# A change to a kernel

A Trainium2 kernel in Tile. Each change is traced through the code before it is run; then its result is given, and at the end why.

## The inputs

From the reference program:

~~~python
D_MODEL = 2048
BATCH = 1
SEQ = 256
DEPTH = 2
N_A_LAYERS = DEPTH // 2
N_B_LAYERS = DEPTH - N_A_LAYERS
MEM_LEN = 256
MEM_HEADS = 4
MEM_HEAD_DIM = 128
MEM_WIDTH = MEM_HEADS * MEM_HEAD_DIM
MIX_WIDTH = D_MODEL
POOL_WIDTH = MIX_WIDTH - MEM_WIDTH
POOL_WINDOWS = (2, 4, 8, 16)
N_POOL_GROUPS = len(POOL_WINDOWS)
POOL_GROUP = POOL_WIDTH // N_POOL_GROUPS
DIFF_HEAD_DIM = 64
DIFF_V_DIM = 2 * DIFF_HEAD_DIM
DIFF_HEADS = POOL_WIDTH // DIFF_V_DIM
DIFF_QK_WIDTH = DIFF_HEADS * DIFF_HEAD_DIM
DIFF_V_WIDTH = DIFF_HEADS * DIFF_V_DIM
KV_WIDTH = 2 * DIFF_QK_WIDTH + DIFF_V_WIDTH
ROPE_THETA = 500000.0
ROPE_DIM = DIFF_HEAD_DIM // 4
D_FF = 4 * D_MODEL
Q_BLOCK = 128
EPS = 1e-6
NEG_INF = -1e30
kernel_name = 'yoco_pool_diffattn_memory_hybrid'
_drawn_inputs = setup_inputs
def setup_inputs(seed: int = 0) -> dict:
    key = jax.random.key(seed)
    ks = jax.random.split(key, 20)
    f32 = jnp.float32
    def nrm(k, shape, scale):
        return jax.random.normal(k, shape, f32) * scale
    def gain(k, shape, noise=0.02):
        return 1.0 + noise * jax.random.normal(k, shape, f32)
    return {
        'x': nrm(ks[0], (BATCH, SEQ, D_MODEL), 1.0),
        'mem': nrm(ks[1], (BATCH, MEM_LEN, D_MODEL), 1.0),
        'mix_norm': gain(ks[2], (DEPTH, D_MODEL)),
        'w_in': nrm(ks[3], (DEPTH, D_MODEL, MIX_WIDTH), D_MODEL ** -0.5),
        'w_out': nrm(ks[4], (DEPTH, MIX_WIDTH, D_MODEL), 0.5 * MIX_WIDTH ** -0.5),
        'mem_norm': gain(ks[5], (DEPTH, D_MODEL)),
        'w_mem_kv': nrm(ks[6], (DEPTH, D_MODEL, 2 * MEM_WIDTH), D_MODEL ** -0.5),
        'mem_q_norm': gain(ks[7], (DEPTH, MEM_HEAD_DIM)),
        'mem_k_norm': gain(ks[8], (DEPTH, MEM_HEAD_DIM)),
        'ffn_norm': gain(ks[9], (DEPTH, D_MODEL)),
        'w_ff1': nrm(ks[10], (DEPTH, D_MODEL, D_FF), D_MODEL ** -0.5),
        'w_ff2': nrm(ks[11], (DEPTH, D_FF, D_MODEL), 0.5 * D_FF ** -0.5),
        'pool_w': nrm(ks[12], (N_A_LAYERS, N_POOL_GROUPS, POOL_GROUP, POOL_GROUP), POOL_GROUP ** -0.5),
        'pool_scale': gain(ks[13], (N_A_LAYERS, POOL_WIDTH), 0.1),
        'kv_norm': gain(ks[14], (D_MODEL,)),
        'w_kv': nrm(ks[15], (D_MODEL, KV_WIDTH), D_MODEL ** -0.5),
        'k_norm': gain(ks[16], (DIFF_HEAD_DIM,)),
        'q_norm': gain(ks[17], (N_B_LAYERS, DIFF_HEAD_DIM)),
        'diff_lambda': nrm(ks[18], (N_B_LAYERS, 4, DIFF_HEAD_DIM), 0.1),
        'subln_norm': gain(ks[19], (N_B_LAYERS, DIFF_V_DIM)),
    }
def setup_inputs(seed=0):
    import zlib
    import numpy as np
    out = dict(_drawn_inputs(seed))
    spreads = {}
    factors = {'mix_norm': 6.318,
     'mem_norm': 8.0,
     'mem_q_norm': 8.0,
     'mem_k_norm': 8.0,
     'ffn_norm': 3.539,
     'kv_norm': 8.0,
     'k_norm': 8.0,
     'q_norm': 8.0,
     'subln_norm': 8.0}
    for name, (base, spread) in spreads.items():
        noise = np.random.default_rng([zlib.crc32(name.encode()), seed]).standard_normal(out[name].shape)
        drawn = base * np.exp(spread * noise) if base else spread * noise
        out[name] = __import__('jax').numpy.asarray(drawn.astype(out[name].dtype))
    for name, factor in factors.items():
        out[name] = (out[name] * factor).astype(out[name].dtype)
    return out
~~~

## The kernel

This version passes the check below. Parts that the changes do not touch are left out, as marked.

~~~python
import math
from contextlib import ExitStack
import numpy as np
import concourse.bass as bass
import concourse.tile as tile
from concourse import mybir
from concourse._compat import with_exitstack
F32 = mybir.dt.float32
F32R = mybir.dt.float32r
BF16 = mybir.dt.bfloat16
AF = mybir.ActivationFunctionType
ALU = mybir.AluOpType
AX = mybir.AxisListType
PSUM = bass.MemoryType.PSUM
P = 128
T = 256
NK = 16
HEADS = 12
EPS = 1e-6
LAM_INIT = 0.8 - 0.6 * math.exp(-0.3)
NH = 725
NBLK = 5796
# ... lines 23 to 32 stand in the diff
    def __init__(self, nc, wst, wpool):
        self.nc, self.wst, self.wpool = nc, wst, wpool
        self.order = []
        self.pos = 0
        self.loaded = 0
        self.raw = {}
        self.split = {}
        self.done = 0
    def load(self, upto):
        while self.loaded < min(upto, NH):
# ... lines 43 to 49 stand in the diff
        nq = NBLK // 4
        while self.done < min(q + 1 + self.AHEAD, nq):
            i = self.done
            self.load(i // 2 + 3)
            src = self.raw[i // 2][:, (i % 2) * 512 : (i % 2) * 512 + 512]
            hi = self.wpool.tile([P, 512], F32R, tag="hi", bufs=5, name=f"hi{i}")
            lo = self.wpool.tile([P, 512], F32R, tag="lo", bufs=5, name=f"lo{i}")
            self.nc.scalar.copy(hi, src)
            self.nc.vector.tensor_sub(lo, src, hi.bitcast(F32))
            self.split[i] = (hi, lo)
            if i % 2:
                del self.raw[i // 2]
            self.done += 1
    def block(self, what):
        q, j = divmod(self.pos, 4)
        self.fill(q)
        self.order.append(what)
        self.pos += 1
        hi, lo = self.split[q]
        s = slice(j * P, j * P + P)
        if j == 3:
            del self.split[q]
        return hi[:, s], lo[:, s]
    def wide(self, what):
        q, j = divmod(self.pos, 4)
        assert j == 0
        self.fill(q)
        self.order.append(what)
# ... lines 78 to 84 stand in the diff
    wp = ctx.enter_context(tc.tile_pool(name="wp", bufs=1))
    tp = ctx.enter_context(tc.tile_pool(name="tp", bufs=1))
    pp = ctx.enter_context(tc.tile_pool(name="pp", bufs=1, space=PSUM))
    nc.scalar.preload_act_table_set("natural_log_exp_and_others")
    feed = Feed(nc, wst, wp)
    pend = {}
    now = [0]
    def at(d, fn):
        pend.setdefault(now[0] + d, []).append(fn)
    def tick():
        now[0] += 1
        for fn in pend.pop(now[0], []):
            fn()
# ... lines 98 to 104 stand in the diff
    def stt(out, a, s, b, op0, op1, **kw):
# ... lines 106 to 118 stand in the diff
    ones_b = cp.tile([P, P], F32, name="ones_b")
    eps = cp.tile([P, 1], F32, name="eps")
    lnc = cp.tile([P, 1], F32, name="lnc")
    nc.vector.memset(ones_d, 1.0 / 2048)
    nc.vector.memset(eps, EPS)
    nc.vector.memset(lnc, LNC)
    nc.gpsimd.memset(ones_h, 1.0 / 128)
    nc.gpsimd.memset(ones_b, 0.0)
    nc.gpsimd.memset(ones_b[0:64, 0:64], 1.0 / 64)
    nc.gpsimd.memset(ones_b[64:128, 64:128], 1.0 / 64)
    def gcol(c):
        return param[:, c : c + 1]
    def rsqrt(out, mean):
        l = vt("rs_l")
        nc.scalar.activation(l, mean, AF.Ln, bias=eps)
        h = vt("rs_h")
        nc.scalar.activation(h, l, AF.Exp, bias=lnc, scale=-0.5)
        t = vt("rs_t")
        nc.scalar.activation(t, h, AF.Square)
# ... lines 138 to 143 stand in the diff
        nc.scalar.activation(dst[:, 0:T], src, AF.Copy, scale=g)
        stt(dst[:, T : 2 * T], src, g, dst[:, 0:T].bitcast(F32), ALU.mult, ALU.subtract)
    def split_plain(dst, src):
        nc.scalar.copy(dst[:, 0:T], src)
        nc.vector.tensor_sub(dst[:, T : 2 * T], src, dst[:, 0:T].bitcast(F32))
    def a_part(ps, w, l, n, ks, xs, first=True, last=True):
        for i, k in enumerate(ks):
            hi, lo = feed.block((w, l, k, n, 1))
            nc.tensor.matmul(ps, hi, xs[:, k, :], start=first and i == 0, stop=False)
            nc.tensor.matmul(
                ps[:, T : 2 * T], lo, xs[:, k, 0:T], start=False, stop=last and i == len(ks) - 1
            )
            if feed.pos % 4 == 0:
                tick()
    def c_tile(ps, w, l, n, ks, xs):
        for i, k in enumerate(ks):
            hi, lo = feed.block((w, l, k, n, 1))
            nc.tensor.matmul(ps[:, 0:T], hi, xs[:, k, 0:T], start=i == 0, stop=False)
            nc.tensor.matmul(ps[:, 0:T], hi, xs[:, k, T : 2 * T], start=False, stop=False)
# ... lines 163 to 187 stand in the diff
    def columns(name, bc):
        t = pp.tile([P, 512], F32, tag="t", bufs=1, name="tc_" + name)
        for i in range(2):
# ... lines 191 to 222 stand in the diff
        def turn():
            t4 = pp.tile([P, 2, T], F32, tag="t", bufs=1, name="mt")
            for mb in range(2):
                for t in range(2):
                    nc.tensor.transpose(
                        t4[:, mb, t * P : t * P + P], e[:, t, mb * P : mb * P + P], ident
                    )
            nc.scalar.copy(pT, t4)
        def pv():
            o = pp.tile([P, T], F32, tag="o", bufs=1, name="mo")
            for mb in range(2):
# ... lines 234 to 260 stand in the diff
        def up(q):
            z = sp.tile([P, NK, 512], F32R, tag=sz[q % 2], name=f"z{l}_{q}")
            zs[q] = z
            for i in range(NK):
# ... lines 265 to 279 stand in the diff
            for n in range(NK):
                ps = mmt("ff2")
                for i in range(NK):
                    hi, lo = feed.block(("w_ff2", l, q * NK + i, n, 1))
                    nc.tensor.matmul(ps, hi, z[:, i, :], start=i == 0, stop=False)
                    nc.tensor.matmul(
                        ps[:, T : 2 * T], lo, z[:, i, 0:T], start=False, stop=i == NK - 1
                    )
                    if feed.pos % 4 == 0:
                        tick()
                resid_add(ps, n)
                if done:
                    done(n)
# ... lines 293 to 299 left out
        return lambda done: down(3, done)
    big = sp.tile([P, 6144], F32, tag="big", name="big0")
# ... lines 302 to 306 left out
    mk = big[:, 3264:4288].rearrange("p (h t) -> p h t", h=4)
    ebuf = [
        big[:, 4288 + i * 512 : 4800 + i * 512].rearrange("p (a t) -> p a t", a=2) for i in range(2)
    ]
    pTb = big[:, 5312:5824].rearrange("p (a t) -> p a t", a=2)
    for u in ups:
# ... lines 313 to 376 stand in the diff
        up = ups[g % 2]
# ... lines 378 to 384 stand in the diff
            d = 1 << s
            lo = 2 * d - 1
            nxt = sbs[s % 2]
            nc.vector.tensor_add(nxt[:, :, lo:], cur[:, :, lo:], cur[:, :, lo - d : 272 - d])
            cur = nxt
        res = sbs[(g + 1) % 2][:, :, 16:]
        stt(res, cur[:, :, 16:], 1.0 / w, up[:, :, 16:], ALU.mult, ALU.subtract)
        inv = const[:, C_INV : C_INV + w].unsqueeze(1).to_broadcast([P, 3, w])
        nc.vector.tensor_mul(res[:, :, 0:w], cur[:, :, 16 : 16 + w], inv)
# ... lines 394 to 402 stand in the diff
                nc.tensor.matmul(ps[:, 0:T], hi, x_i[:, 0:T], start=i == 0, stop=False)
                nc.tensor.matmul(ps[:, 0:T], hi, x_i[:, T : 2 * T], start=False, stop=False)
# ... lines 405 to 412 stand in the diff
    group_u(1)
# ... lines 414 to 428 stand in the diff
    down(lambda n: resid_done(n, [(x_kv, G_KV), (x_mx, G_MIX + 16)]))
    kv = sp.tile([P, 6144], F32, tag="big", name="big1")
    kT = kv[:, 0:3072].rearrange("p (c t) -> p c t", c=12)
    vv = kv[:, 3072:6144].rearrange("p (a d) -> p a d", a=2)
    def rope_tables(g, scale):
        tabs = []
        for i, c in enumerate((C_COS, C_SIN)):
            t = cp.tile([P, T], F32, tag=f"rope{i}", name=f"rope{i}")
            nc.vector.tensor_scalar(
                out=t, in0=const[:, c : c + T], scalar1=gcol(g + i), scalar2=scale,
                op0=ALU.mult, op1=ALU.mult,
            )
# ... lines 441 to 447 stand in the diff
        nc.scalar.activation(sq, raw, AF.Square)
        sh = vt("qk_sh")
        nc.vector.stream_shuffle(sh, raw, swap)
        t1 = vt("qk_t1")
        nc.gpsimd.tensor_mul(t1, raw, tabs[0])
        nc.vector.tensor_mul(sh, sh, tabs[1])
        t3 = vt("qk_t3")
        nc.vector.tensor_add(t3, t1, sh)
        def stats():
            st = stat("st_qk")
            nc.tensor.matmul(st, ones_b, sq, start=True, stop=True)
            y = vt("qk_y")
            rsqrt(y, st)
            nc.vector.tensor_mul(dst, t3, y)
        at(lag, stats)
    mems1 = sp.tile([P, NK, 512], F32R, tag="S0", name="mems1")
    def mem_again(p):
        t = wp.tile([P, 4, T], F32, tag="raw", bufs=3, name="memraw1")
        nc.sync.dma_start(t, memT[:, 4 * p : 4 * p + 4, :])
        for k in range(4):
            at(
                6 + 2 * k,
# ... lines 470 to 491 stand in the diff
    mqg1 = mem_gain(1)
# ... lines 493 to 499 stand in the diff
    for t in range(2):
        nc.scalar.activation(mv1[:, t, :], ps[t], AF.Copy, scale=mem_c[0][:, t : t + 1])
    e1b = [att[:, 2048 + i * 512 : 2560 + i * 512].rearrange("p (m t) -> p m t", m=2) for i in range(2)]
    e0b = [att[:, 3072 + i * 256 : 3328 + i * 256].rearrange("p (m t) -> p m t", m=2) for i in range(2)]
    ab = [att[:, 3584 + i * 384 : 3968 + i * 384] for i in range(2)]
    aTb = [att[:, 4352 + i * 384 : 4736 + i * 384] for i in range(2)]
# ... lines 506 to 533 stand in the diff
            for m, q in enumerate((q1, q2)):
                kk = kT[hh : hh + 64, 6 * m + j, :]
                nc.tensor.matmul(s1[:, m, :], q[hh : hh + 64, P:T], kk, start=True, stop=False)
                nc.tensor.matmul(s1[:, m, P:T], idb, mkb, start=False, stop=True)
            for m, q in enumerate((q1, q2)):
# ... lines 539 to 556 stand in the diff
                stt(dst, e[:, 0, :], zr[:, 2 * i : 2 * i + 1], e[:, 1, :], ALU.mult, ALU.add)
        def turn():
            t3 = pp.tile([P, 384], F32, tag="t", bufs=1, name="dt")
            for i in range(3):
# ... lines 561 to 624 stand in the diff
    c = np.zeros((P, NCST), np.float32)
    c[:, C_ID : C_ID + P] = np.eye(P)
    c[:, C_MASK : C_MASK + P] = np.where(np.arange(P)[None, :] > np.arange(P)[:, None], -1e30, 0.0)
    pos = np.arange(T, dtype=np.float32)
    inv = np.float32(500000.0) ** (-(np.arange(8, dtype=np.float32) * np.float32(2.0)) / np.float32(16.0))
    ang = (pos[:, None] * inv[None, :].astype(np.float32)).astype(np.float32)
    cos, sin = np.cos(ang).T, np.sin(ang).T
# ... lines 632 to 639 left out
def _params(a):
    p = np.zeros((P, NPAR), np.float32)
    for l in range(2):
        p[:, G_MIX + 16 * l : G_MIX + 16 * l + 16] = a["mix_norm"][l].reshape(16, P).T
        p[:, G_MEM + 16 * l : G_MEM + 16 * l + 16] = a["mem_norm"][l].reshape(16, P).T
        p[:, G_FFN + 16 * l : G_FFN + 16 * l + 16] = a["ffn_norm"][l].reshape(16, P).T
        p[:, G_MQ + l] = a["mem_q_norm"][l]
        p[:, G_MK + l] = a["mem_k_norm"][l]
    p[:, G_KV : G_KV + 16] = a["kv_norm"].reshape(16, P).T
    p[:, G_PS : G_PS + 12] = a["pool_scale"][0].reshape(12, P).T
    turn = np.arange(64)
    turn[0:8], turn[8:16] = np.arange(8, 16), np.arange(0, 8)
    for c, g in ((G_QN, a["q_norm"][0]), (G_KN, a["k_norm"])):
        for b in (0, 64):
# ... lines 654 to 660 stand in the diff
    from concourse.bass_utils import run_bass_kernel_spmd as _run
    a = {k: np.asarray(v) for k, v in inputs.items()}
    def chunks(v):
        return np.ascontiguousarray(v.reshape(T, NK, P).transpose(2, 1, 0))
    arrays = {
# ... lines 666 to 671 stand in the diff
    args = [
        nc.dram_tensor(n, v.shape, mybir.dt.from_np(v.dtype), kind="ExternalInput").ap()
        for n, v in arrays.items()
    ]
    args.append(nc.dram_tensor("in_w", (NH, P, 1024), F32, kind="ExternalInput").ap())
    args.append(nc.dram_tensor("out_y", (P, NK, T), F32, kind="ExternalOutput").ap())
    with tile.TileContext(nc) as tc:
        order = trunk(tc, *args)
    w = np.zeros((NH, P, 1024), np.float32)
    mats = {n: a[n] for n in ("w_in", "w_out", "w_mem_kv", "w_ff1", "w_ff2")}
# ... lines 682 to 693 left out
~~~

## The check

Each version is built for the chip and then run in the instruction-level simulator with its race detector on. The run must end, and the outputs must be finite and agree with the reference within bounds. A version can fail by a data race, a semaphore race, a deadlock, NaN or inf, wrong values, a read of memory that it has not written, or a refusal by the build. The simulator fills memory that was never written with NaN and refuses most reads of bytes that still belong to an earlier tile. Tile gives a tile its slot at its first write; tiles of one tag take their slots in the order in which the code first writes them, while other ready work may be reordered; a deadlock over slots is found when the kernel is built.

## Change 1, to the kernel above

~~~diff
--- before.py
+++ after.py
@@ -23,10 +23,11 @@
 CN = 0.5 ** (1.0 / 3.0)
 LNC = math.log(CN)
 G_MIX, G_MEM, G_FFN, G_KV = 0, 32, 64, 96
-G_PS, G_MQ, G_MK, G_QN, G_KN, G_SUB, G_LAM = 112, 124, 126, 128, 130, 132, 133
-NPAR = G_LAM + 256
+G_PS, G_MQ, G_MK, G_QN, G_KN, G_SUB = 112, 124, 126, 128, 130, 132
+NPAR = 133
 C_ID, C_MASK, C_COS, C_SIN, C_INV = 0, 128, 256, 512, 768
 NCST = 784
+NLAM = 256
 WIN = (2, 4, 8, 16)
 class Feed:
     AHEAD = 4
@@ -43,7 +44,10 @@
             h = self.loaded
             n = min(1024, (NBLK - 8 * h) * P)
             t = self.wpool.tile([P, 1024], F32, tag="raw", bufs=3, name=f"raw{h}")
-            self.nc.sync.dma_start(t[:, :n], self.wst[h, :, :n])
+            step = 512 if h == 0 else 1024
+            for c in range(0, n, step):
+                m = min(step, n - c)
+                self.nc.sync.dma_start(t[:, c : c + m], self.wst[h, :, c : c + m])
             self.raw[h] = t
             self.loaded += 1
     def fill(self, q):
@@ -78,7 +82,7 @@
         self.pos += 4
         return self.split.pop(q)
 @with_exitstack
-def trunk(ctx: ExitStack, tc: tile.TileContext, xT, memT, par, cst, wst, yT):
+def trunk(ctx: ExitStack, tc: tile.TileContext, xT, memT, par, lam, cst, wst, yT):
     nc = tc.nc
     cp = ctx.enter_context(tc.tile_pool(name="cp", bufs=1))
     sp = ctx.enter_context(tc.tile_pool(name="sp", bufs=1))
@@ -98,7 +102,7 @@
     def flush():
         while pend:
             tick()
-    def vt(name, bufs=12):
+    def vt(name, bufs=9):
         return tp.tile([P, T], F32, tag="v", bufs=bufs, name=name)
     def mmt(name):
         return pp.tile([P, 512], F32, tag="mm", bufs=3, name=name)
@@ -106,13 +110,22 @@
         nc.vector.scalar_tensor_tensor(out=out, in0=a, scalar=s, in1=b, op0=op0, op1=op1, **kw)
     param = cp.tile([P, NPAR], F32, name="param")
     const = cp.tile([P, NCST], F32, name="const")
-    nc.gpsimd.dma_start(param, par)
-    memraw = sp.tile([P, 2 * NK, T], F32, tag="S1", name="memraw")
-    for p in range(4):
-        nc.sync.dma_start(memraw[:, 4 * p : 4 * p + 4, :], memT[:, 4 * p : 4 * p + 4, :])
-        feed.load(min(p + 1, 3))
+    lamt = cp.tile([P, NLAM], F32, name="lamt")
+    memraw = sp.tile([P, NK, T], F32, tag="S1", name="memraw")
+    resid = cp.tile([P, NK, T], F32, name="resid")
+    nc.sync.dma_start(param, par)
+    def load_mem(k, n):
+        nc.sync.dma_start(memraw[:, k : k + n, :], memT[:, k : k + n, :])
+    def load_x(k, n):
+        nc.sync.dma_start(resid[:, k : k + n, :], xT[:, k : k + n, :])
+    load_mem(0, 1)
+    feed.load(1)
+    load_mem(1, 2)
+    feed.load(2)
+    load_mem(3, 2)
+    feed.load(3)
     nc.gpsimd.dma_start(const, cst)
-    resid = cp.tile([P, NK, T], F32, name="resid")
+    nc.gpsimd.dma_start(lamt, lam)
     ident = const[:, C_ID : C_ID + P]
     ones_d = cp.tile([P, P], F32, name="ones_d")
     ones_h = cp.tile([P, P], F32, name="ones_h")
@@ -138,6 +151,14 @@
         t2 = vt("rs_t2")
         stt(t2, mean, EPS, t, ALU.add, ALU.mult)
         stt(out, t2, 3.0 * CN * CN, h, ALU.subtract, ALU.mult, reverse0=True)
+    def rsqrt_cols(out, v):
+        n = v.shape[-1]
+        w = [tp.tile([P, 8], F32, tag="w8", bufs=8, name="rc")[:, :n] for _ in range(4)]
+        nc.scalar.activation(w[0], v, AF.Ln)
+        nc.scalar.activation(w[1], w[0], AF.Exp, bias=lnc, scale=-0.5)
+        nc.vector.tensor_mul(w[2], w[1], w[1])
+        nc.vector.tensor_mul(w[3], w[2], v)
+        stt(out, w[3], 3.0 * CN * CN, w[1], ALU.subtract, ALU.mult, reverse0=True)
     def stat(name):
         return pp.tile([P, T], F32, tag="st", bufs=1, name=name)
     def split_gain(dst, src, g):
@@ -163,25 +184,21 @@
             nc.tensor.matmul(ps[:, 0:T], lo, xs[:, k, 0:T], start=False, stop=i == len(ks) - 1)
             if feed.pos % 4 == 0:
                 tick()
+    def wide_step(ps, what, xs, k):
+        hi, lo = feed.wide(what)
+        for t in range(2):
+            xh = xs[:, k, t * P : t * P + P]
+            xl = xs[:, k, T + t * P : T + t * P + P]
+            nc.tensor.matmul(ps[t], xl, hi, start=k == 0, stop=False)
+            nc.tensor.matmul(ps[t], xh, hi, start=False, stop=False)
+            nc.tensor.matmul(ps[t], xh, lo, start=False, stop=k == NK - 1)
+        tick()
     def b_tile(ps, w, l, c, xs):
         for k in range(NK):
-            hi, lo = feed.wide((w, l, k, c, 4))
-            for t in range(2):
-                xh = xs[:, k, t * P : t * P + P]
-                xl = xs[:, k, T + t * P : T + t * P + P]
-                nc.tensor.matmul(ps[t], xh, hi, start=k == 0, stop=False)
-                nc.tensor.matmul(ps[t], xl, hi, start=False, stop=False)
-                nc.tensor.matmul(ps[t], xh, lo, start=False, stop=k == NK - 1)
-            tick()
-    def sum_squares_piece(src, scratch, out):
-        nc.scalar.activation(scratch, src, AF.Square)
-        nc.vector.tensor_reduce(
-            out=out, in_=scratch.rearrange("p k t -> p t k"), axis=AX.X, op=ALU.add
-        )
-    def rstd_from(name, parts):
+            wide_step(ps, (w, l, k, c, 4), xs, k)
+    def rstd_from(name):
         st = stat("st_" + name)
-        for i, a in enumerate(parts):
-            nc.tensor.matmul(st, ones_d, a, start=i == 0, stop=i == len(parts) - 1)
+        nc.tensor.matmul(st, ones_d, acc[name], start=True, stop=True)
         r = cp.tile([P, T], F32, tag="r_" + name, name="r_" + name)
         rsqrt(r, st)
         return r
@@ -191,32 +208,52 @@
             nc.tensor.transpose(t[:, i * P : i * P + P], bc[:, i * P : i * P + P], ident)
         col = cp.tile([P, 2], F32, tag="c_" + name, name="c_" + name)
         nc.vector.tensor_copy(col, t.rearrange("p (a b) -> p a b", b=P)[:, 0:2, 0])
-        return col
-    def mem_norm(src, r, gain, dst):
-        raw = vt("mn_raw")
-        nc.vector.tensor_mul(raw, src, r)
+        col2 = cp.tile([P, 2], F32, tag="d_" + name, name="d_" + name)
+        nc.vector.tensor_mul(col2, col, col)
+        return col, col2
+    def mem_norm(src, r, gain, dst, lag=2):
+        nc.vector.tensor_mul(dst, src, r)
         sq = vt("mn_sq")
-        nc.scalar.activation(sq, raw, AF.Square)
+        nc.scalar.activation(sq, dst, AF.Square)
         def stats():
             st = stat("st_mn")
             nc.tensor.matmul(st, ones_h, sq, start=True, stop=True)
             y = vt("mn_y")
             rsqrt(y, st)
-            stt(dst, raw, gain, y, ALU.mult, ALU.mult)
-        at(2, stats)
-    def mem_head(q, k, v, e, pT, out, lag):
+            stt(dst, dst, gain, y, ALU.mult, ALU.mult)
+        at(lag, stats)
+    def mem_head(src, gq, cols, k, v, e, pT, out):
+        q = tp.tile([P, T], F32, tag="q", bufs=2, name="mq")
+        sq = vt("mq_sq")
+        nc.scalar.activation(q, src, AF.Copy, scale=gq)
+        nc.scalar.activation(sq, src, AF.Square)
+        y = tp.tile([P, 2], F32, tag="m2", bufs=12, name="mq_y")
+        def stats():
+            st = stat("st_mq")
+            for t in range(2):
+                nc.tensor.matmul(
+                    st[:, 2 * t : 2 * t + 2], sq[:, t * P : t * P + P], ones_h[:, 0:2],
+                    start=True, stop=True,
+                )
+            v2 = tp.tile([P, 2], F32, tag="m2", bufs=12, name="mq_v")
+            nc.vector.tensor_mul(v2, st[:, 0:4].rearrange("p (a b) -> p a b", b=2)[:, :, 0], cols[1])
+            nc.vector.tensor_scalar_add(v2, v2, EPS)
+            rsqrt_cols(y, v2)
+            nc.vector.tensor_mul(y, y, cols[0])
         def scores():
             s = pp.tile([P, 2, T], F32, tag="s", bufs=2, name="ms")
             for t in range(2):
                 nc.tensor.matmul(s[:, t, :], q[:, t * P : t * P + P], k, start=True, stop=True)
-            m = tp.tile([P, 2], F32, tag="m2", bufs=4, name="mm_max")
+            m = tp.tile([P, 2], F32, tag="m2", bufs=12, name="mm_max")
             nc.vector.tensor_reduce(out=m, in_=s, axis=AX.X, op=ALU.max, negate=True)
-            z = tp.tile([P, 2], F32, tag="m2", bufs=4, name="mm_sum")
+            nc.vector.tensor_mul(m, m, y)
+            z = tp.tile([P, 2], F32, tag="m2", bufs=12, name="mm_sum")
             for t in range(2):
                 nc.scalar.activation(
-                    e[:, t, :], s[:, t, :], AF.Exp, bias=m[:, t : t + 1], accum_out=z[:, t : t + 1]
+                    e[:, t, :], s[:, t, :], AF.Exp, bias=m[:, t : t + 1], scale=y[:, t : t + 1],
+                    accum_out=z[:, t : t + 1],
                 )
-            zr = tp.tile([P, 2], F32, tag="m2", bufs=4, name="mm_rec")
+            zr = tp.tile([P, 2], F32, tag="m2", bufs=12, name="mm_rec")
             nc.vector.reciprocal(zr, z)
             for t in range(2):
                 nc.vector.tensor_scalar_mul(e[:, t, :], e[:, t, :], zr[:, t : t + 1])
@@ -234,27 +271,33 @@
                 nc.tensor.matmul(o, v(mb), pT[:, mb, :], start=mb == 0, stop=mb == 1)
             nc.scalar.copy(out[:, 0:T], o)
             nc.vector.tensor_sub(out[:, T : 2 * T], o, out[:, 0:T].bitcast(F32))
-        at(lag, scores)
-        at(lag + 2, turn)
-        at(lag + 4, pv)
+        at(1, stats)
+        at(2, scores)
+        at(5, turn)
+        at(6, pv)
     def mem_gain(l):
         g = cp.tile([P, 1], F32, tag=f"mqg{l}", name=f"mqg{l}")
         nc.vector.tensor_scalar_mul(g, gcol(G_MQ + l), 128.0 ** -0.5)
         return g
     acc = {}
+    def add_square(key, src, first, act=False):
+        if first:
+            acc[key] = tp.tile([P, T], F32, tag="acc", bufs=2, name="acc")
+            nc.gpsimd.tensor_mul(acc[key], src, src)
+            return
+        sq = tp.tile([P, T], F32, tag="psq", bufs=3, name="psq")
+        if act:
+            nc.scalar.activation(sq, src, AF.Square)
+        else:
+            nc.gpsimd.tensor_mul(sq, src, src)
+        nc.gpsimd.tensor_add(acc[key], acc[key], sq)
     def resid_add(ps, n):
         nc.vector.tensor_add(resid[:, n, :], resid[:, n, :], ps[:, 0:T])
         nc.vector.tensor_add(resid[:, n, :], resid[:, n, :], ps[:, T : 2 * T])
     def resid_done(n, splits):
         for dst, g in splits:
             split_gain(dst[:, n, :], resid[:, n, :], gcol(g + n))
-        if n == 0:
-            acc[0] = tp.tile([P, T], F32, tag="acc", name="acc")
-            nc.gpsimd.tensor_mul(acc[0], resid[:, n, :], resid[:, n, :])
-        else:
-            sq = tp.tile([P, T], F32, tag="psq", bufs=2, name="psq")
-            nc.gpsimd.tensor_mul(sq, resid[:, n, :], resid[:, n, :])
-            nc.gpsimd.tensor_add(acc[0], acc[0], sq)
+        add_square("x", resid[:, n, :], n == 0)
     def ffn(l, xs, sz, last):
         zs = {}
         r = [None]
@@ -265,15 +308,15 @@
                 ps = mmt("ff1")
                 a_part(ps, "w_ff1", l, q * NK + i, range(NK), xs)
                 if r[0] is None:
-                    r[0] = rstd_from("x", [acc[0]])
+                    r[0] = rstd_from("x")
                 c = vt("ff_c")
                 nc.scalar.copy(c, ps[:, T : 2 * T])
                 y = vt("ff_y")
                 nc.vector.tensor_add(y, ps[:, 0:T], c)
                 stt(y, y, 0.0, r[0], ALU.max, ALU.mult)
-                nc.scalar.activation(z[:, i, 0:T], y, AF.Square)
                 z2 = vt("ff_z2")
-                nc.gpsimd.tensor_mul(z2, y, y)
+                nc.scalar.activation(z2, y, AF.Square)
+                nc.scalar.copy(z[:, i, 0:T], z2)
                 nc.vector.tensor_sub(z[:, i, T : 2 * T], z2, z[:, i, 0:T].bitcast(F32))
         def down(q, done):
             z = zs.pop(q)
@@ -313,64 +356,54 @@
         nc.vector.memset(u[:, :, 0:16], 0.0)
     mv = cp.tile([P, 2, 512], F32, name="mv")
     mems = sp.tile([P, NK, 512], F32R, tag="S0", name="mems0")
-    parts = []
-    for p in range(4):
-        for k in range(4 * p, 4 * p + 4):
-            split_gain(mems[:, k, :], memraw[:, k, :], gcol(G_MEM + k))
     xs = sp.tile([P, NK, 512], F32R, tag="S2", name="xs0")
-    mem_r = [None]
-    mem_c = [None]
-    def mem_stats():
-        for p in range(4):
-            a = vt("msq")
-            sum_squares_piece(
-                memraw[:, 4 * p : 4 * p + 4, :], memraw[:, NK + 4 * p : NK + 4 * p + 4, :], a
-            )
-            parts.append(a)
-    at(1, mem_stats)
-    xparts = []
-    def load_x(p):
-        nc.sync.dma_start(resid[:, 4 * p : 4 * p + 4, :], xT[:, 4 * p : 4 * p + 4, :])
-    def x_sq(p):
-        a = vt("xsq")
-        sum_squares_piece(
-            resid[:, 4 * p : 4 * p + 4, :], memraw[:, NK + 4 * p : NK + 4 * p + 4, :], a
-        )
-        xparts.append(a)
-    for p in range(4):
-        at(5 + 2 * p, lambda p=p: load_x(p))
-        at(16 + 3 * p, lambda p=p: x_sq(p))
-        for k in range(4 * p, 4 * p + 4):
-            at(
-                8 + 2 * p + k,
-                lambda k=k: split_gain(xs[:, k, :], resid[:, k, :], gcol(G_MIX + k)),
-            )
-    r_x = [None]
-    def x_stats():
-        r_x[0] = rstd_from("x", xparts)
-    at(27, x_stats)
+    def mem_chunk(k):
+        split_gain(mems[:, k, :], memraw[:, k, :], gcol(G_MEM + k))
+        add_square("mem", memraw[:, k, :], k == 0)
+    def x_chunk(k):
+        split_gain(xs[:, k, :], resid[:, k, :], gcol(G_MIX + k))
+        add_square("x", resid[:, k, :], k == 0, act=True)
+    mem_chunk(0)
+    kps = [mmt("mk0") for _ in range(3)] + [pp.tile([P, 512], F32, tag="o", bufs=1, name="mk0")]
+    vps = [pp.tile([P, 512], F32, tag="s", bufs=2, name="mv0") for _ in range(2)]
+    for k in range(NK):
+        if k + 1 < NK:
+            mem_chunk(k + 1)
+        if k % 2 == 0 and k + 5 < NK:
+            load_mem(k + 5, min(2, NK - k - 5))
+        if 2 <= k and k % 2 == 0:
+            load_x(k - 2, 2)
+        if k >= 6:
+            x_chunk(k - 6)
+        for n in range(4):
+            hi, lo = feed.block(("w_mem_kv", 0, k, n, 1))
+            ps = kps[n][:, 0:T]
+            nc.tensor.matmul(ps, hi, mems[:, k, 0:T], start=k == 0, stop=False)
+            nc.tensor.matmul(ps, hi, mems[:, k, T : 2 * T], start=False, stop=False)
+            nc.tensor.matmul(ps, lo, mems[:, k, 0:T], start=False, stop=k == NK - 1)
+        tick()
+        wide_step(vps, ("w_mem_kv", 0, k, 1, 4), mems, k)
+    load_x(14, 2)
+    for k in range(10, NK):
+        at(k - 9, lambda k=k: x_chunk(k))
+    mem_r = rstd_from("mem")
+    mem_c = columns("mem", mem_r)
     for n in range(4):
-        ps = mmt("mk0")
-        a_part_ps = ps
-        c_tile(ps, "w_mem_kv", 0, n, range(NK), mems)
-        if n == 0:
-            mem_r[0] = rstd_from("mem", parts)
-            mem_c[0] = columns("mem", mem_r[0])
-        mem_norm(ps[:, 0:T], mem_r[0], gcol(G_MK + 0), mk[:, n, :])
-    ps = [mmt("mv0a"), mmt("mv0b")]
-    b_tile(ps, "w_mem_kv", 0, 1, mems)
+        mem_norm(kps[n][:, 0:T], mem_r, gcol(G_MK + 0), mk[:, n, :], 2 + n)
     for t in range(2):
-        nc.scalar.activation(mv[:, t, :], ps[t], AF.Copy, scale=mem_c[0][:, t : t + 1])
+        nc.scalar.activation(mv[:, t, :], vps[t], AF.Copy, scale=mem_c[0][:, t : t + 1])
     cat = sp.tile([P, NK, 512], F32R, tag="S0", name="cat0")
     mqg0 = mem_gain(0)
+    r_x = c_x = None
     for h in range(4):
         ps = mmt("mq0")
         c_tile(ps, "w_in", 0, 12 + h, range(NK), xs)
-        q = tp.tile([P, T], F32, tag="q", bufs=2, name="mq")
-        mem_norm(ps[:, 0:T], r_x[0], mqg0, q)
+        if h == 0:
+            r_x = rstd_from("x")
+            c_x = columns("x", r_x)
         mem_head(
-            q, mk[:, h, :], lambda mb, h=h: mv[:, mb, h * P : h * P + P], ebuf[h % 2], pTb,
-            cat[:, 12 + h, :], 5,
+            ps[:, 0:T], mqg0, c_x, mk[:, h, :], lambda mb, h=h: mv[:, mb, h * P : h * P + P],
+            ebuf[h % 2], pTb, cat[:, 12 + h, :],
         )
     pooled = sp.tile([P, 12, 512], F32R, tag="S1", name="pooled")
     def group_u(g):
@@ -378,7 +411,7 @@
         for c in range(3):
             ps = mmt("u")
             c_tile(ps, "w_in", 0, 3 * g + c, range(NK), xs)
-            nc.vector.tensor_mul(up[:, c, 16:], ps[:, 0:T], r_x[0])
+            nc.vector.tensor_mul(up[:, c, 16:], ps[:, 0:T], r_x)
         w = WIN[g]
         cur = up
         for s in range(g + 1):
@@ -394,9 +427,9 @@
         nc.vector.tensor_sub(res[:, :, 0:w], res[:, :, 0:w], up[:, :, 16 : 16 + w])
         for c in range(3):
             split_plain(pooled[:, 3 * g + c, :], res[:, c, :])
-    def group_w(g):
+    def group_w(g, tag="mm"):
         for n in range(3):
-            ps = mmt("pw")
+            ps = pp.tile([P, 512], F32, tag=tag, bufs=2 if tag == "s" else 3, name="pw")
             for i in range(3):
                 hi, lo = feed.block(("pool_w", g, i, n, 1))
                 x_i = pooled[:, 3 * g + i, :]
@@ -405,8 +438,21 @@
                 nc.tensor.matmul(ps[:, 0:T], lo, x_i[:, 0:T], start=False, stop=i == 2)
                 if feed.pos % 4 == 0:
                     tick()
-            g_ps = gcol(G_PS + 3 * g + n)
-            split_gain(cat[:, 3 * g + n, :], ps[:, 0:T], g_ps)
+            split_gain(cat[:, 3 * g + n, :], ps[:, 0:T], gcol(G_PS + 3 * g + n))
+    def out_tiles(l, cat, ks, lead, fx, between):
+        first = [mmt("wo") for _ in range(3)]
+        for n in range(3):
+            a_part(first[n], "w_out", l, n, ks[:lead], cat, last=False)
+        between()
+        for n in range(NK):
+            if n < 3:
+                ps = first[n]
+                a_part(ps, "w_out", l, n, ks[lead:], cat, first=False)
+            else:
+                ps = mmt("wo")
+                a_part(ps, "w_out", l, n, ks, cat)
+            resid_add(ps, n)
+            resid_done(n, [(fx, G_FFN + 16 * l)])
     group_u(3)
     group_u(2)
     group_w(3)
@@ -414,15 +460,12 @@
     group_w(2)
     group_u(0)
     group_w(1)
-    group_w(0)
-    flush()
+    def last_group():
+        group_w(0, "s")
+        flush()
     fx = sp.tile([P, NK, 512], F32R, tag="S2", name="fx0")
     order0 = [9, 10, 11, 6, 7, 8, 3, 4, 5, 12, 13, 14, 15, 0, 1, 2]
-    for n in range(NK):
-        ps = mmt("wo0")
-        a_part(ps, "w_out", 0, n, order0, cat)
-        resid_add(ps, n)
-        resid_done(n, [(fx, G_FFN)])
+    out_tiles(0, cat, order0, 13, fx, last_group)
     down = ffn(0, fx, ("S1", "S0"), False)
     x_kv = sp.tile([P, NK, 512], F32R, tag="S2", name="x_kv")
     x_mx = sp.tile([P, NK, 512], F32R, tag="S1", name="x_mx")
@@ -441,7 +484,7 @@
             tabs.append(t)
         return tabs
     swap = [i + 8 for i in range(8)] + list(range(8)) + list(range(16, 32))
-    def qk_norm(src, r, tabs, dst, lag=2):
+    def k_norm(src, r, tabs, dst, lag=2):
         raw = tp.tile([P, T], F32, tag="raw2", bufs=3, name="qk_raw")
         nc.vector.tensor_mul(raw, src, r)
         sq = vt("qk_sq")
@@ -470,22 +513,22 @@
                 lambda k=k: split_gain(mems1[:, 4 * p + k, :], t[:, k, :], gcol(G_MEM + 16 + 4 * p + k)),
             )
     for p in range(4):
-        at(4 + 8 * p, lambda p=p: mem_again(p))
+        at(46 + 9 * p, lambda p=p: mem_again(p))
     r1 = None
     ktab = rope_tables(G_KN, 1.0)
     for n in range(12):
         ps = mmt("k1")
         c_tile(ps, "w_kv", 0, n, range(NK), x_kv)
         if r1 is None:
-            r1 = rstd_from("x", [acc[0]])
-            col1 = columns("x", r1)
-        qk_norm(ps[:, 0:T], r1, ktab, kT[:, n, :])
+            r1 = rstd_from("x")
+            c1 = columns("x", r1)
+        k_norm(ps[:, 0:T], r1, ktab, kT[:, n, :])
     for c in range(3):
         ps = [mmt("v1a"), mmt("v1b")]
         b_tile(ps, "w_kv", 0, 3 + c, x_kv)
         for t in range(2):
             nc.scalar.activation(
-                vv[:, t, 512 * c : 512 * c + 512], ps[t], AF.Copy, scale=col1[:, t : t + 1]
+                vv[:, t, 512 * c : 512 * c + 512], ps[t], AF.Copy, scale=c1[0][:, t : t + 1]
             )
     att = sp.tile([P, 8192], F32, tag="S2", name="att")
     mk1 = att[:, 0:1024].rearrange("p (h t) -> p h t", h=4)
@@ -493,7 +536,7 @@
     for n in range(4):
         ps = mmt("mk1")
         c_tile(ps, "w_mem_kv", 1, n, range(NK), mems1)
-        mem_norm(ps[:, 0:T], mem_r[0], gcol(G_MK + 1), mk1[:, n, :])
+        mem_norm(ps[:, 0:T], mem_r, gcol(G_MK + 1), mk1[:, n, :])
     ps = [mmt("mv1a"), mmt("mv1b")]
     b_tile(ps, "w_mem_kv", 1, 1, mems1)
     mv1 = att[:, 1024:2048].rearrange("p (a d) -> p a d", a=2)
@@ -506,28 +549,63 @@
     pT1 = att[:, 5120:5632].rearrange("p (a t) -> p a t", a=2)
     qb = [att[:, 5632 + i * 256 : 5888 + i * 256] for i in range(6)]
     em1 = [att[:, 7168 + i * 512 : 7680 + i * 512].rearrange("p (a t) -> p a t", a=2) for i in range(2)]
-    lp = param[:, G_LAM : G_LAM + 256].rearrange("p (a d) -> p a d", a=4)
-    ld = tp.tile([P, 2], F32, tag="m2", bufs=4, name="ld")
+    lp = lamt.rearrange("p (a d) -> p a d", a=4)
+    ld = tp.tile([P, 2], F32, tag="m2", bufs=12, name="ld")
     for i in range(2):
         lt = vt("lt")
         nc.vector.tensor_mul(lt[:, 0:64], lp[:, 2 * i, :], lp[:, 2 * i + 1, :])
         nc.vector.tensor_reduce(out=ld[:, i : i + 1], in_=lt[:, 0:64], axis=AX.X, op=ALU.add)
-    le = tp.tile([P, 2], F32, tag="m2", bufs=4, name="le")
+    le = tp.tile([P, 2], F32, tag="m2", bufs=12, name="le")
     nc.scalar.activation(le, ld, AF.Exp)
     nlam = cp.tile([P, 1], F32, name="nlam")
     nc.vector.tensor_sub(nlam, le[:, 1:2], le[:, 0:1])
     nc.vector.tensor_scalar_add(nlam, nlam, -LAM_INIT)
     gsub = cp.tile([P, 1], F32, name="gsub")
     nc.vector.tensor_scalar_mul(gsub, gcol(G_SUB), 1.0 - LAM_INIT)
+    ones_p = cp.tile([P, 2], F32, name="ones_p")
+    nc.vector.tensor_copy(ones_p, ones_b[:, 0:P:64])
     idb = cp.tile([P, P], BF16, name="idb")
     nc.vector.tensor_copy(idb, ident)
     mkb = cp.tile([P, P], BF16, name="mkb")
     nc.vector.tensor_copy(mkb, const[:, C_MASK : C_MASK + P])
     cat1 = sp.tile([P, NK, 512], F32R, tag="S0", name="cat1")
-    def diff_head(h, q1, q2, lag):
+    def q_rope(src, dst, sq):
+        raw = tp.tile([P, T], F32, tag="raw2", bufs=3, name="q_raw")
+        nc.scalar.copy(raw, src)
+        nc.scalar.activation(sq, raw, AF.Square)
+        sh = vt("q_sh")
+        nc.vector.stream_shuffle(sh, raw, swap)
+        t1 = vt("q_t1")
+        nc.gpsimd.tensor_mul(t1, raw, qtab[0])
+        nc.vector.tensor_mul(sh, sh, qtab[1])
+        nc.vector.tensor_add(dst, t1, sh)
+    def pair_stats(sqs, y):
+        def go():
+            st = stat("st_q")
+            for t in range(2):
+                for m in range(2):
+                    c = 4 * t + 2 * m
+                    nc.tensor.matmul(
+                        st[:, c : c + 2], sqs[m][:, t * P : t * P + P], ones_p,
+                        start=True, stop=True,
+                    )
+            v = tp.tile([P, 8], F32, tag="w8", bufs=8, name="pv")
+            for t in range(2):
+                nc.vector.tensor_scalar(
+                    out=v[:, 4 * t : 4 * t + 4], in0=st[:, 4 * t : 4 * t + 4],
+                    scalar1=c1[1][:, t : t + 1], scalar2=EPS, op0=ALU.mult, op1=ALU.add,
+                )
+            rsqrt_cols(y, v)
+            for t in range(2):
+                nc.vector.tensor_scalar_mul(
+                    y[:, 4 * t : 4 * t + 4], y[:, 4 * t : 4 * t + 4], c1[0][:, t : t + 1]
+                )
+        return go
+    def diff_head(h, q1, q2, y, lag):
         hh = (h % 2) * 64
         j = h // 2
         e1, e0, a, aT = e1b[h % 2], e0b[h % 2], ab[h % 2], aTb[h % 2]
+        yh = y.rearrange("p (t m h) -> p t m h", t=2, m=2)[:, :, :, h % 2]
         def scores():
             s1 = pp.tile([P, 2, T], F32, tag="s", bufs=2, name="s1")
             s0 = pp.tile([P, 2, P], F32, tag="s", bufs=2, name="s0")
@@ -539,18 +617,20 @@
                 kk = kT[hh : hh + 64, 6 * m + j, 0:P]
                 nc.tensor.matmul(s0[:, m, :], q[hh : hh + 64, 0:P], kk, start=True, stop=False)
                 nc.tensor.matmul(s0[:, m, :], idb, mkb, start=False, stop=True)
-            mx = tp.tile([P, 4], F32, tag="m4", bufs=4, name="mx")
-            z = tp.tile([P, 4], F32, tag="m4", bufs=4, name="z")
-            for i, s, e in ((0, s1, e1), (2, s0, e0)):
-                nc.vector.tensor_reduce(out=mx[:, i : i + 2], in_=s, axis=AX.X, op=ALU.max, negate=True)
+            mx = tp.tile([P, 4], F32, tag="m4", bufs=6, name="mx")
+            z = tp.tile([P, 4], F32, tag="m4", bufs=6, name="z")
+            for i, t, s, e in ((0, 1, s1, e1), (2, 0, s0, e0)):
+                mi = mx[:, i : i + 2]
+                nc.vector.tensor_reduce(out=mi, in_=s, axis=AX.X, op=ALU.max, negate=True)
+                nc.vector.tensor_mul(mi, mi, yh[:, t, :])
                 for m in range(2):
                     nc.scalar.activation(
-                        e[:, m, :], s[:, m, :], AF.Exp,
-                        bias=mx[:, i + m : i + m + 1], accum_out=z[:, i + m : i + m + 1],
+                        e[:, m, :], s[:, m, :], AF.Exp, bias=mx[:, i + m : i + m + 1],
+                        scale=yh[:, t, m : m + 1], accum_out=z[:, i + m : i + m + 1],
                     )
-            zr = tp.tile([P, 4], F32, tag="m4", bufs=4, name="zr")
+            zr = tp.tile([P, 4], F32, tag="m4", bufs=6, name="zr")
             nc.vector.reciprocal(zr, z)
-            zl = tp.tile([P, 2], F32, tag="m2", bufs=4, name="zl")
+            zl = tp.tile([P, 2], F32, tag="m2", bufs=12, name="zl")
             nc.vector.tensor_scalar_mul(zl, zr.rearrange("p (i m) -> p i m", m=2)[:, :, 1], nlam)
             for i, e, dst in ((0, e1, a[:, P : P + T]), (1, e0, a[:, 0:P])):
                 nc.vector.tensor_scalar_mul(e[:, 1, :], e[:, 1, :], zl[:, i : i + 1])
@@ -561,64 +641,65 @@
                 nc.tensor.transpose(t3[:, i * P : i * P + P], a[:, i * P : i * P + P], ident)
             nc.scalar.copy(aT, t3)
         def pv():
-            o = pp.tile([P, T], F32, tag="o", bufs=1, name="do")
+            o = pp.tile([P, 2, P], F32, tag="o", bufs=1, name="do")
             hs = slice(h * P, h * P + P)
-            nc.tensor.matmul(o, vv[:, 0, hs], aT[:, 0:T], start=True, stop=False)
-            nc.tensor.matmul(o[:, P:T], vv[:, 1, hs], aT[:, T : T + P], start=False, stop=True)
-            osb = tp.tile([P, T], F32, tag="osb", bufs=2, name="osb")
+            nc.tensor.matmul(o[:, 0, :], aT[:, 0:P], vv[:, 0, hs], start=True, stop=True)
+            nc.tensor.matmul(o[:, 1, :], aT[:, P:T], vv[:, 0, hs], start=True, stop=False)
+            nc.tensor.matmul(o[:, 1, :], aT[:, T : T + P], vv[:, 1, hs], start=False, stop=True)
+            osb = tp.tile([P, 2, P], F32, tag="osb", bufs=2, name="osb")
             nc.vector.tensor_copy(osb, o)
-            sq = vt("o_sq")
-            nc.scalar.activation(sq, osb, AF.Square)
-            def stats():
-                st = stat("st_o")
-                nc.tensor.matmul(st, ones_h, sq, start=True, stop=True)
-                y = vt("o_y")
-                rsqrt(y, st)
-                f = vt("o_f")
-                stt(f, osb, gsub, y, ALU.mult, ALU.mult)
-                split_plain(cat1[:, h, :], f)
-            at(3, stats)
+            ss = tp.tile([P, 2], F32, tag="m2", bufs=12, name="o_ss")
+            junk = vt("o_sq")
+            for t in range(2):
+                nc.scalar.activation(
+                    junk[:, t * P : t * P + P], osb[:, t, :], AF.Square, accum_out=ss[:, t : t + 1]
+                )
+            v = tp.tile([P, 2], F32, tag="m2", bufs=12, name="o_v")
+            nc.vector.tensor_scalar(
+                out=v, in0=ss, scalar1=1.0 / P, scalar2=EPS, op0=ALU.mult, op1=ALU.add
+            )
+            yo = tp.tile([P, 2], F32, tag="m2", bufs=12, name="o_y")
+            rsqrt_cols(yo, v)
+            for t in range(2):
+                nc.vector.tensor_scalar_mul(osb[:, t, :], osb[:, t, :], yo[:, t : t + 1])
+            def back():
+                f = pp.tile([P, T], F32, tag="st", bufs=1, name="o_t")
+                for t in range(2):
+                    nc.tensor.transpose(f[:, t * P : t * P + P], osb[:, t, :], ident)
+                split_gain(cat1[:, h, :], f, gsub)
+            at(4, back)
         at(lag, scores)
         at(lag + 3, turn)
         at(lag + 4, pv)
     qtab = rope_tables(G_QN, 0.125)
-    nq = 0
     for j in range(6):
-        qs = []
+        qs, sqs = [], []
         for m in range(2):
             ps = mmt("q1")
             c_tile(ps, "w_in", 1, 6 * m + j, range(NK), x_mx)
-            q = qb[nq % 6]
-            nq += 1
-            qk_norm(ps[:, 0:T], r1, qtab, q)
+            q = qb[(2 * j + m) % 6]
+            sq = tp.tile([P, T], F32, tag="qsq", bufs=3, name="qsq")
+            q_rope(ps[:, 0:T], q, sq)
             qs.append(q)
-        diff_head(2 * j, qs[0], qs[1], 5)
-        diff_head(2 * j + 1, qs[0], qs[1], 9)
+            sqs.append(sq)
+        y = tp.tile([P, 8], F32, tag="y8", bufs=3, name="y8")
+        at(1, pair_stats(sqs, y))
+        diff_head(2 * j, qs[0], qs[1], y, 2)
+        diff_head(2 * j + 1, qs[0], qs[1], y, 5)
     for h in range(4):
         ps = mmt("mq1")
         c_tile(ps, "w_in", 1, 12 + h, range(NK), x_mx)
-        q = tp.tile([P, T], F32, tag="q", bufs=2, name="mq")
-        mem_norm(ps[:, 0:T], r1, mqg1, q)
         mem_head(
-            q, mk1[:, h, :], lambda mb, h=h: mv1[:, mb, h * P : h * P + P], em1[h % 2], pT1,
-            cat1[:, 12 + h, :], 5,
+            ps[:, 0:T], mqg1, c1, mk1[:, h, :], lambda mb, h=h: mv1[:, mb, h * P : h * P + P],
+            em1[h % 2], pT1, cat1[:, 12 + h, :],
         )
     fx1 = sp.tile([P, NK, 512], F32R, tag="S1", name="fx1")
-    lead = [mmt("wo1") for _ in range(3)]
-    for n in range(3):
-        a_part(lead[n], "w_out", 1, n, range(12), cat1, last=False)
-    flush()
-    for n in range(NK):
-        if n < 3:
-            ps = lead[n]
-            a_part(ps, "w_out", 1, n, range(12, 16), cat1, first=False)
-        else:
-            ps = mmt("wo1")
-            a_part(ps, "w_out", 1, n, range(NK), cat1)
-        resid_add(ps, n)
-        resid_done(n, [(fx1, G_FFN + 16)])
+    out_tiles(1, cat1, list(range(NK)), 12, fx1, flush)
     down = ffn(1, fx1, ("S2", "S0"), True)
-    down(lambda n: nc.gpsimd.dma_start(yT[:, n, :], resid[:, n, :]))
+    def store(n):
+        queue = nc.sync if n >= 13 else nc.gpsimd
+        queue.dma_start(yT[:, n, :], resid[:, n, :])
+    down(store)
     assert feed.pos == NBLK, feed.pos
     return feed.order
 def _constants():
@@ -654,7 +735,6 @@
             p[b : b + 64, c] = g
             p[b : b + 64, c + 1] = g[turn]
     p[:, G_SUB] = a["subln_norm"][0]
-    p[:, G_LAM:] = a["diff_lambda"][0].reshape(1, 256)
     return p
 def kernel(**inputs):
     import concourse.bacc as _bacc
@@ -666,6 +746,7 @@
         "in_x": chunks(a["x"][0]),
         "in_mem": chunks(a["mem"][0]),
         "in_par": _params(a),
+        "in_lam": np.ascontiguousarray(np.broadcast_to(a["diff_lambda"][0].reshape(1, NLAM), (P, NLAM))),
         "in_cst": _constants(),
     }
     nc = _bacc.Bacc("TRN2", target_bir_lowering=False, num_devices=1)
~~~

### Trace

1. The hunks in order.
 - Constants: `NPAR = 133`; the lambda rows move to a new input `lam`, tile `lamt`.
 - `Feed.load`: slab 0 arrives in two DMAs.
 - `trunk` signature gains `lam`; `vt` goes from 12 slots to 9.
 - Start: `memraw` halves to `[P, NK, T]`; `load_mem` and `load_x` run on the sync queue.
 - `rsqrt_cols` is new, tag `w8`, 8 slots.
 - `wide_step` is cut out of `b_tile`; `rstd_from` reads `acc[name]`.
 - `columns` returns the column and its square; `mem_norm` works in place; `mem_head` applies the norm as exp scale.
 - `add_square` keeps keyed sums in tag `acc`, 2 slots; the ffn squares once.
 - Layer 0 memory projection is one loop over `k`, banks `mm` x3, `o`, `s` x2; `xs` is split by `x_chunk`.
 - `group_w` gains a tag; `out_tiles` is shared.
 - Layer 1: `q_rope`, `pair_stats`, `diff_head` with scale `yh`, transposed `pv`, and `store` on two queues.
 - Host: `in_lam` is added and the `G_LAM` fill goes.

2. Lambda rows. `args` follows dictionary order: x, mem, par, lam, cst, then wst and yT, which matches `xT, memT, par, lam, cst, wst, yT`. `nc.gpsimd.dma_start(lamt, lam)` writes all 256 columns before `lp` is formed. The highest param column in use is `G_SUB` = 132, inside 133. Agreed.

3. Slab 0: n = 1024, step 512, so c = 0 and 512 cover `t[:, 0:1024]`. Other slabs make one trip. `raw` still has 3 slots, and `feed.load(3)` fills exactly those before any split.

4. Memory loads. The start writes chunks 0, 1-2 and 3-4. Inside the loop k=0 brings 5-6, k=2 brings 7-8, k=8 brings 13-14, and k=10 brings `min(2, 1)` = chunk 15. The reader is `mem_chunk(k + 1)`: k=0 reads 1, k=4 reads 5, k=12 reads 13, k=14 reads 15. Each load is issued earlier in the code, so Tile sees the read-after-write.

5. Banks in the loop. Do two open groups share a bank? `kps` takes three `mm` slots plus `o`; `vps` takes both `s` slots. That is six distinct banks, and `st` and `t` make eight. Each group has `start=k == 0` in its own bank, so the rule of the Trainium skill (PSUM — Partial Sum Buffer) that `first_mm` clears the bits of the whole bank harms no neighbour. The mems operand for trip k comes from `mem_chunk(k)` one trip before.

6. x loads. `load_x(k - 2, 2)` at k=2 writes resid 0-1; at k=14 it writes 12-13; `load_x(14, 2)` after the loop writes 14-15. Within the loop `x_chunk(k - 6)` at k=6 handles chunk 0 and at k=15 handles chunk 9. So `xs[:, 0..9]` exist when the loop ends, and each resid chunk is loaded before its split.

7. The remaining six chunks: `for k in range(10, NK): at(k - 9, lambda k=k: x_chunk(k))`. Delays are 10 -> 1, 11 -> 2, 12 -> 3, 13 -> 4, 14 -> 5, 15 -> 6 ticks. Do they all run before the first reader of `xs`? Between these calls and the reader stand `rstd_from("mem")`, `columns`, four `mem_norm` and two activations, and none of them calls `tick`.

8. The reader is `c_tile(ps, "w_in", 0, 12 + h, range(NK), xs)` with h=0. The loop consumed 16 x 8 = 128 blocks, so `feed.pos` is 128, a multiple of 4. `c_tile` uses one block per k and ticks only at `if feed.pos % 4 == 0`:
 - i = 0..3 read xs 0..3, then tick +1 emits `x_chunk(10)`;
 - i = 4..7, then tick +2 emits `x_chunk(11)`;
 - i = 8..11 read xs 8..11, all written, then tick +3 emits `x_chunk(12)`;
 - i = 12 reads `xs[:, 12]`, written;
 - i = 13 reads `xs[:, 13]`; its writer waits for tick +4;
 - i = 14 and 15 read chunks with writers at +5 and +6.
 Tick +4 comes only after i = 15. So three stationary-row chunks of `w_in` meet `xs` columns that nothing has written yet.

9. Could something else have filled those bytes? `xs` is the first tile of tag `S2` in `sp`: memraw uses `S1`, mems uses `S0`, and `fx` takes `S2` later. The only writer of `xs` is `split_gain` inside `x_chunk`. Tile derives dependencies from code order, so the matmul of i=13 precedes the later write as write-after-read; reordering cannot bring the write forward. `flush()` does not run before this point. The read therefore finds never-written SBUF, filled with NaN, on every schedule.

10. A second result of the same delay: `r_x = rstd_from("x")` after h=0 reads `acc["x"]` once chunks up to 13 are added, without 14 and 15, which come in h=1. Even with finite bytes the norm would be too small a sum. This stands behind the fault of step 9.

11. The other places, briefly.
 - `mem_norm` in place: `stt(dst, dst, ...)` touches identical positions; `sq` is read by `stats` up to five ticks later, within 9 `v` slots.
 - `acc`: keys `mem` and `x` hold two slots; the third tile is made after `mem` has been read.
 - `rsqrt_cols`: four `w8` tiles plus `pv`'s one fit in 8.
 - `mem_head` stats: two complete `start=True, stop=True` groups in one bank on separate columns; clearing bits leaves the data of the first.
 - `pv`: `o[:, 0, :]` is complete before the `o[:, 1, :]` group opens, so its cleared bits cost nothing.
 - `split_gain(cat1[:, h, :], f, gsub)`: its `stt` has one PSUM input and one SBUF input, legal for VectorE.
 - GpSimd operands in `add_square` are all SBUF.
 - `group_w(0, "s")`: two `s` slots, each read by its split before the third tile's turn.

12. Weighing. Step 8 is certain and is met first, in the first query head of layer 0: the matmul of i=13 reads `xs[:, 13]` before its writer is issued. The bytes were never written, so the forecast is a failure as a read of unwritten memory. NaN from the same read is the nearest other label; the wrong norm of step 10 would only show later.

Verdict before the run: it reads memory that it has not written, or goes out of bounds (chance of passing: 4 in 100).

### Result

The version read memory that it had not written, or went out of bounds.

~~~text
RuntimeError: Attempt to read data for sbuf tensor xs0_106 (id: 22) accessed memory that's uninitialized
~~~

## Trying a fix

Steps 7 and 8 hold the fault, and step 10 the short sum behind it: `xs0_106` is the tile named `xs0`, whose columns 13 to 15 are written at ticks 4 to 6. A repair must emit all six remaining chunks by tick 3, two per tick.

~~~diff
--- before.py
+++ after.py
@@ -386,5 +386,5 @@
     load_x(14, 2)
     for k in range(10, NK):
-        at(k - 9, lambda k=k: x_chunk(k))
+        at(k // 2 - 4, lambda k=k: x_chunk(k))
     mem_r = rstd_from("mem")
     mem_c = columns("mem", mem_r)
~~~

Chunks 10 and 11 now come at tick 1, 12 and 13 at tick 2, 14 and 15 at tick 3, before i = 12 reads `xs`. The sum `acc["x"]` is then complete before `r_x`. No tile or slot is added; `psq` keeps 3 slots and each square is consumed at once. The remaining risk is a fault in the later, much rewritten layer 1 that this read hid, though its slot lifetimes and tick delays look sound. Chance of passing: 87 in 100.

The patched version passed the check.

The run confirms that chunks 10 to 15, two at each of ticks 1 to 3, now precede their matmuls; the patched version was not run on a chip. It cures the fault and completes the sum over x. It gives up only the spread over six ticks. The cause's "must emit all six remaining chunks by tick 3, two per tick" is not exact: chunks 10 and 11 are due by tick 2, 12 to 15 by tick 3, and two per tick is one choice.

## Why change 1 failed

The deciding rule is Tile's: it takes its dependencies from code order, so a write issued later cannot feed an earlier read.

The kernel before the change also used `at`, but its last split stood at tick 8 + 6 + 15 = 29, and `c_tile` four times plus `b_tile` gave 16 + 16 = 32 ticks before the first read. A chip would presumably multiply whatever bytes SBUF held there, so its result would be wrong too (inferred, not run).

The trace in hindsight. Step 8 decided it, and its count of ticks against the index i holds when recounted; step 9 gives the right consequence.

Step 9 calls `split_gain` the only writer of `xs` although some lines are left out; the message supports it. The second fault, in step 10, is real by the code but was not seen in a run, since the read stopped the failing version first. The patched version lacks it: all 16 chunks are added by tick 3, before `rstd_from("x")` is called.

To carry over. When a change queues producers with a delay in ticks, count the ticks that run between the queueing and each reader's own index, not just before the reading loop. Check the last chunks, and any sum taken over all chunks.
